# A change to a kernel

A Trainium2 kernel in raw Bass. Each change is traced through the code before it is run; then its result is given, and at the end why.

## The inputs

From the reference program:

~~~python
D_MODEL = 1024
BATCH = 1
SEQ = 256
DEPTH = 2
D_MIX = D_MODEL
ATT_HEADS = 8
ATT_HD = 64
D_ATT = ATT_HEADS * ATT_HD
D_CONV = 256
CONV_GROUPS = 4
CONV_K = 31
D_RNN = 256
RNN_BLOCKS = 4
RNN_BD = D_RNN // RNN_BLOCKS
RNN_CONV_K = 4
RG_C = 8.0
Q_BLOCK = 128
EPS = 1e-6
Q0, Q1 = 0, D_ATT
K0, K1 = Q1, Q1 + D_ATT
V0, V1 = K1, K1 + D_ATT
F0, F1 = V1, V1 + ATT_HEADS
C0, C1 = F1, F1 + 2 * D_CONV
R0, R1 = C1, C1 + D_RNN
G0, G1 = R1, R1 + D_RNN
N_IN = G1
PEER_HEADS = 8
N_KEYS = 128
N_EXPERTS = N_KEYS * N_KEYS
D_KEY = 256
D_HALF = D_KEY // 2
TOPK = 16
TOK_CHUNK = 128
GRID_W = 64
CTX_LEN = 256
N_EVEN = (DEPTH + 1) // 2
N_ODD = DEPTH // 2
MIX_WIDTH = D_MODEL
DA_HEADS = 4
DA_DK = 64
DA_DV = 2 * DA_DK
MLA_HEADS = 4
MLA_NOPE = 128
MLA_ROPE = 64
MLA_V = 128
MLA_Q_LORA = 256
MLA_KV_LORA = 128
EV_IN = 3 * DA_HEADS * 2 * DA_DK + MLA_Q_LORA + MLA_KV_LORA + MLA_ROPE
NA_HEADS = 16
NA_DH = 64
NA_KH = 8
NA_KW = 16
D_FF = -(-8 * D_MODEL // (3 * 256)) * 256
def setup_inputs(seed=0):
    out = dict(first_inputs(seed))
    for name, value in second_inputs(seed + 1).items():
        if name != "x":
            out[name + "_2"] = value
    return out
def setup_inputs(seed=0):
    import zlib
    import numpy as np
    out = dict(_drawn_inputs(seed))
    spreads = {}
    factors = {'norm1_g': 4.226,
     'conv_dw_b': 3.557,
     'conv_ln_g': 5.264,
     'conv_ln_b': 5.631,
     'rg_b_r': 8.0,
     'rg_b_i': 8.0,
     'norm2_g': 4.131,
     'final_g': 5.522,
     'norm_mix_g_2': 3.751,
     'da_q_g_2': 7.094,
     'da_k_g_2': 8.0,
     'da_lq1_2': 64.0,
     'da_lk1_2': 64.0,
     'da_lq2_2': 8.0,
     'da_lk2_2': 8.0,
     'da_out_g_2': 3.143,
     'mla_q_a_g_2': 8.0,
     'mla_kv_a_g_2': 8.0,
     'mla_q_g_2': 8.0,
     'mla_k_g_2': 8.0,
     'mla_kr_g_2': 8.0,
     'na_q_g_2': 8.0,
     'na_k_g_2': 8.0,
     'na_rpb_2': 7.107}
    for name, (base, spread) in spreads.items():
        noise = np.random.default_rng([zlib.crc32(name.encode()), seed]).standard_normal(out[name].shape)
        drawn = base * np.exp(spread * noise) if base else spread * noise
        out[name] = __import__('jax').numpy.asarray(drawn.astype(out[name].dtype))
    for name, factor in factors.items():
        out[name] = (out[name] * factor).astype(out[name].dtype)
    return out
~~~

## The kernel

This version passes the check below. Parts that the changes do not touch are left out, as marked.

~~~python
import math
from contextlib import ExitStack
import numpy as np
import concourse.bass as bass
from concourse import mybir
F32 = mybir.dt.float32
F32R = mybir.dt.float32r
BF16 = mybir.dt.bfloat16
U32 = mybir.dt.uint32
ALU = mybir.AluOpType
ACT = mybir.ActivationFunctionType
AXX = mybir.AxisListType.X
P = 128
D = 1024
C = D // P
T = 256
# ... lines 17 to 33 left out
N_IN, N_OUT, N_WQ = 20, 8, 16
# ... lines 35 to 37 left out
N1 = N_IN + N_OUT + N_WQ + N_PEER
# ... lines 39 to 44 left out
PROJ = [16, 24]
MOD0 = L * N1
SB = [MOD0, MOD0 + PROJ[0] + N_OUT + N_FIN + N_FOUT]
# ... lines 48 to 54 stand in the diff
CONST = {}
_at = 0
for _name, _w in ([(f"{n}{l}", w) for l in range(L) for n, w in (
# ... lines 58 to 60 left out
        [("gfin", C), ("cc", 2 * C), ("daq", 1), ("dak", 1), ("lq", 2), ("lk", 2), ("dao", 1),
         ("mqa", 2), ("mkva", 1), ("mqn", 1), ("mqr", 1), ("mk", 1), ("mkr", 1), ("naq", 1), ("nak", 1),
         ("pick", 2), ("ident", P), ("ones", P), ("half", P), ("rot", P),
# ... lines 64 to 75 left out
def weight_stream(i):
    out = []
    for l in range(L):
# ... lines 79 to 85 left out
        for kind, q, _ in PHASES:
# ... lines 87 to 105 left out
def constants(i):
# ... lines 107 to 163 left out
    half = 32
# ... lines 165 to 202 left out
def build(nc, wts, mod_d, cst_d, keys_d, mla_d, bias_d, x_d, ctx_d, out_d, stop_after=None):
    ctx = ExitStack()
    with ctx:
# ... lines 206 to 208 left out
        def S(name):
            if name not in sems:
                sems[name] = ctx.enter_context(nc.semaphore(name))
            return sems[name]
# ... lines 213 to 218 left out
        HR = nc.alloc_sbuf_tensor_at("HR", [P, 2, C, T2], F32R, offset=at_hr)
        HA = nc.alloc_sbuf_tensor_at("HA", [P, 2 * C * T2], F32, offset=at_hr)
        Hh, Hl = HR[:, 0], HR[:, 1]
# ... lines 222 to 234 left out
        bank = [ctx.enter_context(nc.psum_tensor(f"bank{i}", [P, 512], F32)) for i in range(8)]
        XS = slice(T, T2)
        def k(name, a=0, b=None):
            at, w = CONST[name]
            return K[:, at + a:at + (w if b is None else b)]
# ... lines 240 to 265 left out
        mixT = area(C, T)
# ... lines 267 to 270 left out
        Pm = [area(3 * P) for _ in range(2)]
# ... lines 272 to 277 left out
        qs = [area(T) for _ in range(2)]
        w1 = area(P)
        g0 = top[0]
        def half(n):
            return area(n // 2).bitcast(BF16)
        if12h = half(2 * T).rearrange("p (a b) -> p a b", a=2)
        gpart = half(3 * T).rearrange("p (a b) -> p a b", a=3)
        grest = area(T)
        Boh = [half(BT * EQ).rearrange("p (a b c) -> p a b c", b=EQ, c=2) for _ in range(2)]
        Bg = [half(3 * BT * EQ).rearrange("p (d a b c) -> p d a b c", d=3, b=EQ, c=2) for _ in range(2)]
# ... lines 288 to 295 left out
        ohb = half(2 * 8 * 16 * 16)
        top[0] -= 8 * 16 * 16
        Aoh = [half(BT * P).rearrange("p (a b c) -> p a b c", b=P, c=2) for _ in range(2)]
        iotar = half(2 * P).rearrange("p (a b) -> p a b", b=2)
# ... lines 300 to 307 left out
        sqg = [area(2, T2) for _ in range(2)]
# ... lines 309 to 315 left out
        def macc(b):
            return bank[7 if b < MODS[1][0] else 2 if b < MODS[2][0] else 5]
        def mturn(b):
            return bank[4 if b < MODS[1][0] else 3 if b < MODS[2][0] else 6]
        mlaw = area(24 * P, at=hi0).rearrange("p (a b) -> p a b", b=P)
        top[0] = hi0 + C * T2 + 4 * C
        AT = [area(4, P) for _ in range(2)]
        sqd = [area(T2) for _ in range(2)]
# ... lines 324 to 327 left out
        hid, sg = area(KF, T2, at=0), [area(T2) for _ in range(2)]
        qN, kN, vN = area(C, T, at=0), area(C, T2), area(4, D)
        NB = 4
        nab = [area(2, T) for _ in range(NB)]
# ... lines 332 to 335 left out
        MIX = (((0, 1), (2, 3), (4, 5), (6,), (7,)), ((0, 1), (2, 3), (4, 5, 6), (7,)))
        MIX_AT = ((28, 29, 30, 31, 33), (41, 49, 61, 65))
# ... lines 338 to 347 stand in the diff
            _n = MULS[name_][1]
        def squares_of(name):
            if name[0] == "n":
                return sq1
            return {"fin": mixT, "c0": sq2[:, :, 0:T], "a0": sq2[:, :, XS], "f1": sq2[:, :, 0:T]}.get(name, sq2)
        NORMS = ["n1.0", "n2.0", "n1.1", "n2.1", "c0", "fin", "a0", "f0", "a1", "f1"]
# ... lines 354 to 364 left out
        one2, half2 = k("ones", 0, 2), k("half").rearrange("p (a b) -> p a b", b=64)[:, :, 0]
        rope_tiles = [raw[:, i, :] for i in (0, 1, 2, 3, 4, 5, 6, 7, 11)] + [raw2[:, 2 * h + 1, :] for h in range(4)]
        block = ctx.enter_context(nc.Block())
        def slot_value(i, it=0):
            return 16 * (i // RAW + 1) + 16 * (R // RAW) * it
        @block.sync
        def _(sp):
            sp.dma_start(K[:], cst_d).then_inc(S("const_in"), 16)
            sp.dma_start(X[:, :, XS], x_d.rearrange("(c p) t -> p c t", p=P)).then_inc(S("x_in"), 16)
# ... lines 374 to 388 left out
            sp.dma_start(out_d.rearrange("(c p) t -> p c t", p=P), X[:, :, XS]).then_inc(S("out"), 16)
            sp.wait_ge(S("out"), 16)
        @block.tensor
# ... lines 392 to 397 stand in the diff
            def rest(i, it=0):
                pe.wait_ge(S("lo_done"), i + 1 + R * it)
                return Wl[:, i % SPL]
            def norm_sums(name, first, count):
# ... lines 402 to 404 left out
                for c in range(first, first + count):
                    pe.wait_ge(S("norm_sq"), C * NORMS.index(name) + c + 1)
# ... lines 407 to 410 left out
            def norm_spread(name):
                pe.wait_ge(S("norm_ri"), NORMS.index(name) + 1)
# ... lines 413 to 424 stand in the diff
                    m = mm(out, w[:, c, :], mh[:, c, :], False, c == C - 1)
                m.then_inc(S("tile_done"), 1)
            def wide(w, half):
                return w[:, 4 * half:4 * half + 4, :].rearrange("p a b -> p (a b)")
            def value_tile(i, j, tts, first, ready=None):
                w = high(i)
                xs = [slice(first + tt * P, first + (tt + 1) * P) for tt in range(tts)]
                for tt in range(tts):
                    if j == 0:
                        ready(tt)
                    for kk in range(2):
                        mm(bank[tt][:, :], Hh[:, 2 * j + kk, xs[tt]], wide(w, kk), j == 0 and kk == 0, False)
                        mm(bank[tt][:, :], Hl[:, 2 * j + kk, xs[tt]], wide(w, kk), False, False)
                w = rest(i)
                for tt in range(tts):
                    for kk in range(2):
                        m = mm(bank[tt][:, :], Hh[:, 2 * j + kk, xs[tt]], wide(w, kk), False, j == 3 and kk == 1)
# ... lines 442 to 450 left out
            def mod_block(l, b):
                if b not in [a for a, _ in MODS]:
                    mod_turn(l, b - 1)
                for half in range(2):
                    for h in range(2):
                        n = 4 * (MODB * l + b) + 2 * half + h
                        pe.wait_ge(S(f"mod_in{n % MSLOT}"), 16 * (n // MSLOT + 1))
                        for u in range(4):
                            m = mm(macc(b)[32 * u:32 * u + 32, half * T:(half + 1) * T], csp[:, 4 * h + u, :],
# ... lines 460 to 467 left out
            Hx = (Hh[:, :, XS], Hl[:, :, XS])
            Hw = (Hh, Hl)
            pe.wait_ge(S("const_in"), 16)
            pe.wait_ge(S("lam_prod"), 1)
            mm(bank[6][:, 0:2], k("ones"), col[:, 60:62], True, True).then_inc(S("lam_mm"), 1)
            for l in range(L):
                t0 = l * N1
                norm_sums(f"n1.{l}", 0, C)
                norm_spread(f"n1.{l}")
                pe.wait_ge(S("csil"), 1)
                pe.wait_ge(S("norm_rt"), NORMS.index(f"n1.{l}") + 1)
                mod_block(l, 0)
                for m_ in range(16):
                    if m_ >= 4:
                        pe.wait_ge(S("proj_ev"), N_EV * l + m_ - 3)
                    feature_tile(t0 + m_, bank[m_ % 4][:, 0:T], *Hx,
                                 ready=None if m_ else lambda c: SPLITS[f"n1.{l}"][0] + c // 2 + 1)
                    if m_ == 1:
                        pe.wait_ge(S("h_mul"), MULS[f"n1.{l}"][1])
# ... lines 487 to 509 left out
                for n in range(4):
                    value_tile(t0 + 16 + n, n, 2, T, lambda tt: pe.wait_ge(S("proj_ev"), N_EV * l + 13 + tt))
# ... lines 512 to 517 left out
                pe.wait_ge(S("mod_out"), 3 * l + 1)
# ... lines 519 to 522 left out
                    mm(b[:, 0:P], qT[po, hc, 0:P], kT[po, hc, 0:P], True, True)
                    mm(b[:, P:3 * P], qT[po, hc, P:T], kT[po, hc, :], True, True).then_inc(S("att_mm"), 1)
                head_scores(0)
# ... lines 526 to 531 stand in the diff
                        pe.wait_ge(S("pt_ev"), HEADS * l + g + 1)
                        if hc >= 2:
                            pe.wait_ge(S("y_ev"), 4 * l + hc - 1)
# ... lines 535 to 546 left out
                    if h in MOD_HEADS:
                        mod_block(l, MOD_HEADS[h])
                    if h == HEADS:
                        pe.wait_ge(S("conv_done"), l + 1)
                        pe.wait_ge(S("y_ev"), 4 * l + 3)
                        for c in range(2):
                            m = mm(bank[0][:, 0:T], k("ones"), yconv[:, c, :], c == 0, c == 1)
                        m.then_inc(S("ln_sum"), 1)
                    if h == HEADS + 1:
                        pe.wait_ge(S("ln_sq"), l + 1)
                        for c in range(2):
                            m = mm(bank[0][:, 0:T], k("ones"), sqc[:, c, :], c == 0, c == 1)
# ... lines 559 to 575 stand in the diff
                for j in range(N_WQ + 1):
                    if j < N_WQ:
                        if j >= 2:
                            pe.wait_ge(S("qs_ev"), N_WQ * l + j - 1)
                        feature_tile(t0 + N_IN + N_OUT + j, bank[j % 2][:, 0:T], *Hx,
                                     ready=None if j else lambda c: SPLITS[f"n2.{l}"][0] + c // 2 + 1)
# ... lines 582 to 592 left out
                p0 = t0 + N_IN + N_OUT + N_WQ
                pe.wait_ge(S("mod_out"), 3 * l + 3)
                for i in range(4):
                    mm(bank[4 + i][:, :], zerob[:, 0:P], zerow, True, False)
                for pi, (kind, q, qb) in enumerate(PHASES):
                    base = p0 + pi * EQ
                    def tile(s, it=0, kind=kind, q=q, base=base):
                        if kind == "u":
                            pe.wait_ge(S("h_ev"), NKEY * l + q * EQ + s + 1 + R * it)
                            feature_tile(base + s, bank[s % 2][:, 0:T], *Hx, it)
                            return
                        gh, gl = Hh[:, s % MV, 0:T], Hl[:, s % MV, 0:T]
# ... lines 605 to 623 left out
                    if pi == 1:
# ... lines 625 to 634 left out
                        for i, what in enumerate(GATED_U1):
# ... lines 636 to 655 left out
                            m = nc.tensor.transpose(bank[n][:, a * T + tt * P:a * T + (tt + 1) * P],
                                                    acc[:, n // 2, tt, c0:c0 + P], ident)
                    m.then_inc(S("acc_tp"), 1)
# ... lines 659 to 664 stand in the diff
                if j - first >= 4:
                    pe.wait_ge(S("gn_out"), j - 3)
                for n in range(srcs):
# ... lines 668 to 675 left out
            def token_spread(t, out, ri):
                pe.wait_ge(S("tn_ri"), t + 1)
                for tb in range(4):
                    m = mm(out[:, tb * P:(tb + 1) * P], ri[:, 2 * tb:2 * tb + 1].broadcast_to([P, P]), ident, True, True)
                m.then_inc(S("tn_bc"), 1)
            def rope_turn(r_):
# ... lines 682 to 685 left out
                mm(bank[7][:, 0:T], k("rot"), rope_tiles[r_][:, XS], True, True).then_inc(S("rope_mm"), 1)
# ... lines 687 to 698 left out
            for l in range(L):
# ... lines 700 to 702 left out
                b4 = b3 + N_FIN
                xs = slice(0, T2) if l == 0 else XS
                w_ = T2 if l == 0 else T
# ... lines 706 to 713 stand in the diff
                            if i >= 4:
                                pe.wait_ge(S("pj_ev"), i - 3)
                            feature_tile(b1 + i, bank[i % 4][:, :], *Hw, ready=None if i else lambda c: SPLITS["a0"][0] + c + 1)
# ... lines 717 to 719 left out
                        if 0 <= j < 11:
                            group_sum(j, 0, 2 if j == 8 else 1, k("half") if j < 8 else k("ones"), T2)
                    pe.wait_ge(S("mla_in"), 16)
                    pe.wait_ge(S("gn_out"), 11)
                    for o in range(16):
# ... lines 725 to 735 left out
                        if o - 1 in MLA_AT:
                            j = MLA_AT.index(o - 1)
# ... lines 738 to 740 left out
                        if o - 3 in MLA_AT:
                            j = MLA_AT.index(o - 3)
                            pe.wait_ge(S("gn_out"), G_MLA + j)
                            token_spread(j, bank[6], grr8[j % 2])
                        if o in ROPE_AT:
                            rope_turn(ROPE_AT.index(o))
# ... lines 747 to 766 left out
                    for n in range(34):
                        if n + 1 < 32:
                            scores(n + 1)
                        if n >= 2:
                            g = n - 2
                            hh, qt = g // 4, g % 4
                            if hh >= 2 and qt == 0:
                                pe.wait_ge(S("o_ev"), hh - 1)
# ... lines 775 to 780 stand in the diff
                            h = n - 18
                            pe.wait_ge(S("u_exp"), 15)
                            token_sum(G_DA + h, bank[1][:, 8 * h:8 * h + 8], sqd[h % 2].unsqueeze(1), 1)
# ... lines 784 to 790 left out
                else:
                    for i in range(24):
                        if 4 <= i < 16:
                            pe.wait_ge(S("pj_ev"), 32 + i - 3)
                        if i < 8:
                            feature_tile(b1 + i, bank[i % 4][:, 0:T], *Hx, ready=None if i else lambda c: SPLITS["a1"][0] + c + 1)
                        elif i < 16:
                            if i == 8:
                                pe.wait_ge(S("h_out"), SPLITS["a1"][1])
                            feature_tile(b1 + i, bank[i % 4][:, :], *Hw)
                        else:
                            value_tile(b1 + i, i % 4, 4, 0, lambda tt, i=i: pe.wait_ge(S("pj_ev"), 32 + i - 3 + tt))
                        j = i - 3
                        if 0 <= j < 16:
# ... lines 805 to 810 stand in the diff
                        if n >= 34:
                            pe.wait_ge(S("u_sc"), n - 32 - 1)
                        mm(bank[2 * (n % 2)][:, :], qN[po, h // 2, qt * P:(qt + 1) * P], kN[po, h // 2, :], True, True)\
                            .then_inc(S("u_mm"), 1)
                    scores(32)
                    for n in range(32, 66):
                        if n + 1 < 64:
                            scores(n + 1)
                        if n >= 34:
# ... lines 820 to 822 left out
                            po = slice(64 * (h % 2), 64 * (h % 2) + 64)
                            if hc >= 2 and h % 2 == 0 and qt == 0:
# ... lines 825 to 830 stand in the diff
                for m_ in range(C):
                    if m_ >= 4:
                        pe.wait_ge(S("res_ev"), 2 * C * l + m_ - 3)
                    feature_tile(b2 + m_, bank[m_ % 4][:, 0:w_], *Hf,
# ... lines 835 to 850 stand in the diff
                        pe.wait_ge(S("mv_lo"), L * NKEY + KF * l + n + 1)
                        for kk in range(2):
                            for m_ in range(4):
                                o, b = bank[4 * (1 - half) + m_][:, 0:w_], 2 * (n % MV) + kk
                                mm(o, w[:, 4 * kk + m_, :], Hh[:, b, 0:w_], j == 0 and kk == 0, False)
                                mm(o, w[:, 4 * kk + m_, :], Hl[:, b, 0:w_], False, False)
                        w = rest(b4 + n)
                        for kk in range(2):
                            for m_ in range(4):
                                m = mm(bank[4 * (1 - half) + m_][:, 0:w_], w[:, 4 * kk + m_, :], Hh[:, 2 * (n % MV) + kk, 0:w_],
                                       False, j == KF // 2 - 1 and kk == 1)
                        m.then_inc(S("tile_done"), 1)
                        if l == 0 and half and 4 <= j < 8:
# ... lines 864 to 866 left out
        def _(act):
# ... lines 868 to 870 left out
            def norm_root(name):
                j, n = NORMS.index(name), 2 * blocks_of(name)
# ... lines 873 to 876 left out
            def hi(upto, it=0):
                while hi_next[0] <= min(upto, (NTILES if stop_after is None else stop_after) - 1):
# ... lines 879 to 881 left out
                    nc.scalar.copy(Wh[:, i % SPL], ring[:, i % RAW]).then_inc(S("hi_done"), 1)
                    hi_next[0] += 1
            def split_high(name, srcs):
                for n, (o, x_) in enumerate(srcs):
                    if name[0] != "m":
                        act.wait_ge(S("h_mul"), MULS[name][0] + n + 1)
                    nc.scalar.copy(o, x_).then_inc(S("h_hi"), 1)
            def value_evac(group, out, tt, tts, tile, sem):
# ... lines 890 to 893 left out
                nc.scalar.copy(out, bank[tt][:, :]).then_inc(S(sem), 1)
# ... lines 895 to 898 left out
            def mod_evac(l, b):
                act.wait_ge(S("mod_mm"), 4 * (MODB * l + b + 1))
                after(act, S("mod_tp"), MODB * l + b - 1)
                nc.scalar.copy(mstage[b % 2], macc(b)[:, :].rearrange("p (a b) -> p a b", a=2)).then_inc(S("mod_ev"), 1)
            for _i in range(2):
                nc.scalar.copy(col[:, 90 + _i:91 + _i], eps[:, :]).then_inc(S("h_ev"), 1)
# ... lines 905 to 907 left out
            for l in range(L):
                for c in range(0, C, 2):
                    if l:
                        act.wait_ge(S("peer_out"), 4 * (l - 1) + c // 2 + 1)
                    norm_square(f"n1.{l}", X[:, :, XS], c, 2)
                norm_root(f"n1.{l}")
                split_high(f"n1.{l}", [(Hh[:, c:c + 2, XS], sq1[:, c:c + 2, :]) for c in (0, 2, 4, 6)])
# ... lines 915 to 957 left out
                for n in range(4):
# ... lines 959 to 962 left out
                            value_evac(l, vtok[:, tt, :], tt, 2, l * N1 + 19, "proj_ev")
                    hi(l * N1 + 16 + n + LEAD)
# ... lines 965 to 970 stand in the diff
                        if h >= 2:
                            act.wait_ge(S("pt_mm"), HEADS * l + h - 1)
# ... lines 973 to 978 left out
                    if h - 1 in MOD_HEADS:
                        mod_evac(l, MOD_HEADS[h - 1])
                    if 1 <= h <= HEADS:
# ... lines 982 to 985 left out
                        nc.scalar.copy(PT[g % 2][:, :], bank[6 + g % 2][:, 0:3 * P]).then_inc(S("pt_ev"), 1)
                    if h >= 2:
                        g = h - 2
# ... lines 989 to 1008 stand in the diff
                        act.wait_ge(S("tile_done"), l * N1 + N_IN + m_ + 1)
                        hi(l * N1 + N_IN + m_ + LEAD)
                    if m_ >= 1:
                        act.wait_ge(S("op_ev"), N_OUT * l + m_)
                        norm_square(f"n2.{l}", X[:, :, XS], m_ - 1, 1)
                norm_root(f"n2.{l}")
                split_high(f"n2.{l}", [(Hh[:, c:c + 2, XS], sq1[:, c:c + 2, :]) for c in (0, 2, 4, 6)])
                mod_evac(l, 11)
                for j in range(N_WQ):
                    act.wait_ge(S("tile_done"), l * N1 + N_IN + N_OUT + j + 1)
                    if j >= 2:
                        act.wait_ge(S("s_mm"), N_WQ * l + j - 1)
                    if j == 0:
                        act.wait_ge(S("h_out"), SPLITS[f"n2.{l}"][1])
                    nc.scalar.copy(qs[j % 2][:, :], bank[j % 2][:, 0:T]).then_inc(S("qs_ev"), 1)
                    hi(l * N1 + N_IN + N_OUT + j + LEAD)
                p0 = l * N1 + N_IN + N_OUT + N_WQ
                for pi, (kind, q, qb) in enumerate(PHASES):
# ... lines 1027 to 1031 left out
                    def h_high(s, it, q, base):
                        act.wait_ge(S("tile_done"), base + s - MV + 1 + R * it)
                        act.wait_ge(S("setup"), 1)
                        nc.scalar.copy(Hh[:, s % MV, 0:T], GH[q % 2][:, bass.ds(it * R + s, 1), :]
# ... lines 1036 to 1052 left out
                    if q >= 2:
                        act.wait_ge(S("tile_done"), p0 + (PHASES.index(("v", q - 2, None)) + 1) * EQ)
# ... lines 1055 to 1069 left out
                for half in range(2):
                    nc.scalar.copy(acc[:, half, 0, :], bank[4 + half][:, :]).then_inc(S("acc_first"), 1)
            norm_root("c0")
            for c in range(0, C, 2):
                act.wait_ge(S("peer_out"), 4 * (L - 1) + c // 2 + 1)
                norm_square("fin", X[:, :, XS], c, 2)
            norm_root("fin")
            def squares(j, srcs, width, bufs=2):
                if j >= 2:
                    act.wait_ge(S("gn_ss"), j - 1)
                for n, s_ in enumerate(srcs):
# ... lines 1081 to 1091 left out
            def mix_high(l, p):
                cs = MIX[l][p]
                xs_ = slice(0, T2) if l == 0 else XS
                nc.scalar.copy(Hh[:, cs[0]:cs[-1] + 1, xs_], mix2[:, cs[0]:cs[-1] + 1, xs_]).then_inc(S("h_hi"), 1)
# ... lines 1096 to 1101 left out
            def norm_shift(l, name, sh):
                for n, (c, s_) in enumerate(pieces_of(name)):
                    act.wait_ge(S("h_mul"), MULS[name][0] + n + 1)
                    xs = slice(s_ * T, (s_ + 1) * T)
                    nc.scalar.activation(Hh[:, c, xs], sq2[:, c, xs], ACT.Identity, bias=modv[l][:, sh * C + c, s_:s_ + 1])\
                        .then_inc(S("h_hi"), 1)
            for l in range(L):
# ... lines 1109 to 1124 left out
                if l == 0:
                    srcs = [[raw[:, i, :]] for i in range(8)] + [[raw[:, 8, :], raw[:, 9, :]], [raw[:, 10, :]], [raw[:, 11, :]]]
                    counts = [64] * 8 + [256, 128, 64]
                    for i in range(16):
                        if i < 15:
                            act.wait_ge(S("tile_done"), b1 + i + 1)
                        if i < 12:
                            nc.scalar.copy(raw[:, i, :], bank[i % 4][:, :]).then_inc(S("pj_ev"), 1)
# ... lines 1133 to 1141 left out
                    for o in range(16):
# ... lines 1143 to 1146 left out
                        if o < 12:
                            nc.scalar.copy(raw2[:, o, :], bank[o % 4][:, :]).then_inc(S("pj_ev"), 1)
# ... lines 1149 to 1155 left out
                    for n in range(34):
# ... lines 1157 to 1170 left out
                        if n >= 2:
                            g = n - 2
                            if g % 4 == 3:
                                act.wait_ge(S("u_pv"), g + 1)
                                nc.scalar.copy(mix2[:, g // 4, :], bank[6 + (g // 4) % 2][:, :]).then_inc(S("o_ev"), 1)
# ... lines 1176 to 1190 left out
                else:
                    for i in range(24):
                        if i < 16 or i % 4 < 3:
                            act.wait_ge(S("tile_done"), b1 + i + 1)
                        if i < 8:
                            nc.scalar.copy(qN[:, i, :], bank[i % 4][:, 0:T]).then_inc(S("pj_ev"), 1)
                        elif i < 16:
                            nc.scalar.copy(kN[:, i - 8, :], bank[i % 4][:, :]).then_inc(S("pj_ev"), 1)
# ... lines 1199 to 1208 left out
                    for n in range(32, 66):
# ... lines 1210 to 1217 left out
                        if n >= 34:
                            g = n - 2
                            if g % 4 == 3:
                                hc = (g - 32) // 4
                                act.wait_ge(S("u_pv"), g + 1)
                                nc.scalar.copy(mix2[:, hc, XS], bank[6 + hc % 2][:, 0:T]).then_inc(S("o_ev"), 1)
# ... lines 1224 to 1246 left out
                for n in range(KF):
                    act.wait_ge(S("tile_done"), max(b4, b4 + n - MV + 1))
                    j, b = n % (KF // 2), 2 * (n % MV)
                    nc.scalar.copy(Hh[:, b:b + 2, 0:w_], hid[:, 2 * j:2 * j + 2, 0:w_]).then_inc(S("mv_hi"), 1)
# ... lines 1251 to 1255 left out
        def _(dve):
            v = nc.vector
            order = [0]
# ... lines 1259 to 1264 left out
            def mod_add(l, a, b):
                dve.wait_ge(S("mod_tp"), MODB * l + b)
                v.tensor_tensor(modv[l][:, 4 * a:4 * b, :], mturn(a)[:, 8 * a:8 * b].rearrange("p (a b) -> p a b", b=2),
                                k(f"mb{l}", 4 * a, 4 * b).unsqueeze(2).broadcast_to([P, 4 * (b - a), 2]), ALU.add)\
                    .then_inc(S("mod_out"), 1)
            lo_next = [0]
            def lo(upto, it=0):
                while lo_next[0] <= min(upto, (NTILES if stop_after is None else stop_after) - 1):
# ... lines 1273 to 1279 left out
                    v.tensor_tensor(Wl[:, i % SPL], ring[:, i % RAW], Wh[:, i % SPL], ALU.subtract).then_inc(S("lo_done"), 1)
                    lo_next[0] += 1
            def split_low(name, srcs):
                for n, (o, x_, h_) in enumerate(srcs):
                    dve.wait_ge(S("h_hi"), SPLITS[name][0] + n + 1)
                    v.tensor_tensor(o, x_, h_, ALU.subtract).then_inc(S("h_out"), 1)
# ... lines 1286 to 1291 left out
            def norm_split(name, x, gains):
                norm_inverse(name)
                for p in range(5):
# ... lines 1295 to 1299 left out
                    if p >= 1:
                        c = 2 * (p - 1)
                        dve.wait_ge(S("h_hi"), SPLITS[name][0] + p)
                        v.tensor_tensor(Hl[:, c:c + 2, XS], sq1[:, c:c + 2, :], Hh[:, c:c + 2, XS], ALU.subtract)\
                            .then_inc(S("h_out"), 1)
# ... lines 1305 to 1327 left out
            for l in range(L):
                t0 = l * N1
# ... lines 1330 to 1349 left out
                lo(t0 + 3 + LEAD)
# ... lines 1351 to 1358 left out
                lo(t0 + 5 + LEAD)
# ... lines 1360 to 1377 left out
                def gate_bias(i):
                    dve.wait_ge(S("bc_mm"), 5 * l + i + 2)
                    src = bank[6 - i % 2][:, :].rearrange("p (a b) -> p a b", a=2)
                    mk = k("mask").unsqueeze(1).broadcast_to([P, 2, P])
# ... lines 1382 to 1414 left out
                v.tensor_tensor(mixT[:, 6:8, :], hs[:, :, :], gateG[:, :, :], ALU.mult).then_inc(S("rnn_out"), 1)
                lo(t0 + N_IN - 2 + LEAD)
                gate_bias(2)
                lo(t0 + N_IN - 1 + LEAD)
# ... lines 1419 to 1424 stand in the diff
                        if h >= 2:
                            dve.wait_ge(S("att_exp"), HEADS * l + h - 1)
# ... lines 1427 to 1435 left out
                    if h >= 1:
# ... lines 1437 to 1447 left out
                        if g == HEADS - 1:
                            dve.wait_ge(S("ln_sum"), l + 1)
                            for c in range(2):
# ... lines 1451 to 1464 stand in the diff
                    v.tensor_tensor(X[:, m_, XS], X[:, m_, XS], bank[m_ % 4][:, 0:T], ALU.add).then_inc(S("op_ev"), 1)
                norm_split(f"n2.{l}", X[:, :, XS], k(f"g2_{l}"))
# ... lines 1467 to 1472 left out
                for j in range(N_WQ):
                    if j == 2:
                        mod_add(l, *MODS[2])
                    lo(t0 + N_IN + N_OUT + j + LEAD)
# ... lines 1477 to 1483 left out
                p0 = t0 + N_IN + N_OUT + N_WQ
                def beside():
                    lo(lo_next[0])
                for tt in range(2):
                    for h in range(PH):
                        seq(v.tensor_tensor(cand.rearrange("p (a b) -> p a b", a=16),
                                            v12[:, tt, 2 * h, :].unsqueeze(2).broadcast_to([P, 16, 16]),
                                            v12[:, tt, 2 * h + 1, :].unsqueeze(1).broadcast_to([P, 16, 16]), ALU.add))
# ... lines 1492 to 1494 left out
                seq(v.tensor_copy(ssf.unsqueeze(2), svf[:, :, 0:1]))
                v.tensor_tensor(svf, svf, ssf.unsqueeze(2).broadcast_to([P, 16, 16]), ALU.subtract).then_inc(S("sv_sub"), 1)
                lo_next[0] = p0 + U_POOL
                beside()
                v.tensor_copy(iota16, k("iota", 0, 16).unsqueeze(2).broadcast_to([P, 16, 2]))
# ... lines 1500 to 1509 left out
                for side in range(2):
                    seq(v.tensor_copy(keyd, keys[:, :, side, :].unsqueeze(3).broadcast_to([P, 16, 16, 2])))
                    seq(v.tensor_tensor(oh, rankb[:, side, :].rearrange("p (a c) -> p a c", c=2).unsqueeze(2).broadcast_to([P, P, 16, 2]),
                                        iota16.unsqueeze(1).broadcast_to([P, P, 16, 2]), ALU.is_equal))
                    beside()
                    seq(v.tensor_tensor(ohk, ohk, keyd.rearrange("p a b c -> p a (b c)").unsqueeze(2).broadcast_to([P, 16, 8, 32]),
# ... lines 1516 to 1529 left out
                v.tensor_tensor(g4, g4, ssum.unsqueeze(3).broadcast_to([P, 2, 8, 16]), ALU.mult).then_inc(S("gate_ready"), 1)
                lo(p0 + EQ + R - 1)
                for tt in range(2):
# ... lines 1533 to 1536 left out
                    seq(v.tensor_tensor(grest[:, ts], b[:, 0:P], gpart[:, 0, ts], ALU.subtract))
# ... lines 1538 to 1540 left out
                v.tensor_copy(iotar, k("iota").unsqueeze(2).broadcast_to([P, P, 2])).then_inc(S("iota_half"), 1)
# ... lines 1542 to 1615 left out
                for half in range(2):
                    v.tensor_copy(acc[:, half, 1, :], bank[6 + half][:, :]).then_inc(S("acc_second"), 1)
# ... lines 1618 to 1622 left out
            def make_gains(l):
                dve.wait_ge(S("mod_out"), 3 * L)
# ... lines 1625 to 1627 left out
            def norm_scaled(l, name, gains, sh):
                norm_inverse(name)
                pieces = pieces_of(name)
                for n in range(len(pieces) + 2):
# ... lines 1632 to 1637 left out
                    if n >= 2:
                        c, s_ = pieces[n - 2]
                        xs = slice(s_ * T, (s_ + 1) * T)
                        dve.wait_ge(S("h_hi"), SPLITS[name][0] + n - 1)
                        v.scalar_tensor_tensor(out=Hl[:, c, xs], in0=sq2[:, c, xs], scalar=modv[l][:, sh * C + c, s_:s_ + 1],
                                               in1=Hh[:, c, xs], op0=ALU.add, op1=ALU.subtract).then_inc(S("h_out"), 1)
# ... lines 1644 to 1661 left out
            def rope(r_):
# ... lines 1663 to 1667 left out
                v.tensor_tensor(t_[:, XS], rtmp[0], rtmp[1], ALU.add).then_inc(S("rope_out"), 1)
                dve.wait_ge(S("rope_out"), r_ + 1)
            def mix_low(l, p):
                cs = MIX[l][p]
                xs_ = slice(0, T2) if l == 0 else XS
                dve.wait_ge(S("h_hi"), SPLITS[f"m{2 + l}"][0] + p + 1)
                v.tensor_tensor(Hl[:, cs[0]:cs[-1] + 1, xs_], mix2[:, cs[0]:cs[-1] + 1, xs_], Hh[:, cs[0]:cs[-1] + 1, xs_],
                                ALU.subtract).then_inc(S("h_out"), 1)
# ... lines 1676 to 1682 left out
            for l in range(L):
# ... lines 1684 to 1691 left out
                if l == 0:
# ... lines 1693 to 1713 left out
                    for n in range(33):
# ... lines 1715 to 1723 left out
                        if n >= 1:
# ... lines 1725 to 1729 left out
                            if g < 16:
# ... lines 1731 to 1733 left out
                                v.scalar_tensor_tensor(out=p[:, 0, 0:nk], in0=p[:, 0, 0:nk], scalar=col[:, a0:a0 + 1],
                                                       in1=p[:, 1, 0:nk], op0=ALU.mult, op1=ALU.subtract).then_inc(S("u_p"), 1)
# ... lines 1736 to 1788 left out
                for half in range(2):
# ... lines 1790 to 1796 left out
                    dve.wait_ge(S("tile_done"), b4 + (half + 1) * (KF // 2))
# ... lines 1798 to 1801 left out
        def _(pool):
# ... lines 1803 to 1815 left out
            for l in range(L):
# ... lines 1817 to 1821 left out
                pool.wait_ge(S("h_out"), SPLITS[f"m{l}"][1])
# ... lines 1823 to 1826 left out
            pool.wait_ge(S("h_out"), SPLITS["a0"][1])
# ... lines 1828 to 1847 left out
~~~

## The check

Each version is built for the chip and then run in the instruction-level simulator with its race detector on. The run must end, and the outputs must be finite and agree with the reference within bounds. A version can fail by a data race, a semaphore race, a deadlock, NaN or inf, wrong values, a read of memory that it has not written, or a refusal by the build. The simulator fills memory that was never written with NaN and refuses most reads of bytes that still belong to an earlier tile.

## Change 1, to the kernel above

~~~diff
--- before.py
+++ after.py
@@ -48,7 +48,7 @@
 NTILES = SB[1] + PROJ[1] + N_OUT + N_FIN + N_FOUT
 MODB = 12
 MODS = [(0, 7), (7, 10), (10, 12)]
-MOD_HEADS = {1: 7, 4: 8, 7: 9}
+MOD_HEADS = {1: 7, 3: 8, 5: 9}
 MSLOT = 4
 U_POOL = 28
 POOL_TILES = [(l * N1 + N_IN + N_OUT, l * N1 + N_IN + N_OUT + N_WQ + U_POOL) for l in range(L)]
@@ -338,10 +338,12 @@
         OUT_RES = 4 * C
         SPLITS = {}
         _n = 0
-        for name_, pieces in (("n1.0", 4), ("m0", 2), ("n2.0", 4), ("n1.1", 4), ("m1", 2), ("n2.1", 4),
+        for name_, pieces in (("n1.0", 4), ("m0", 4), ("n2.0", 4), ("n1.1", 4), ("m1", 4), ("n2.1", 4),
                               ("c0", 8), ("a0", 8), ("m2", 5), ("f0", 16), ("a1", 16), ("m3", 4), ("f1", 8)):
             SPLITS[name_] = (_n, _n + pieces)
             _n += pieces
+        MIX_PARTS = ((6, 7), (0, 1, 2), (3,), (4, 5))
+        OUT_ORDER = [c for p in MIX_PARTS for c in p]
         MULS, _n = {}, 0
         for name_ in ("n1.0", "n2.0", "n1.1", "n2.1", "c0", "a0", "f0", "a1", "f1"):
             MULS[name_] = (_n, _n + SPLITS[name_][1] - SPLITS[name_][0])
@@ -392,6 +394,11 @@
         def _(pe):
             def mm(out, lhsT, rhs, first, last):
                 return nc.tensor.matmul(out, lhsT, rhs, start=first, stop=last)
+            onesb = k("ones").bitcast(BF16)
+            onesw = onesb.unsqueeze(1).broadcast_to([P, 2, 2 * P])
+            def keep_clock(n, b):
+                for _ in range(n):
+                    mm(b[:, :], onesb[:, 0:P], onesw, True, True)
             def high(i, it=0):
                 pe.wait_ge(S("hi_done"), i + 1 + R * it)
                 return Wh[:, i % SPL]
@@ -413,12 +420,12 @@
                 for tb in range(blocks_of(name)):
                     m = mm(spread_bank(name)[:, tb * P:(tb + 1) * P], rr8[:, 2 * tb:2 * tb + 1].broadcast_to([P, P]), ident, True, True)
                 m.then_inc(S("norm_bc"), 1)
-            def feature_tile(i, out, mh, ml, it=0, ready=None):
+            def feature_tile(i, out, mh, ml, it=0, ready=None, order=range(C)):
                 w = high(i, it)
-                for c in range(C):
+                for n, c in enumerate(order):
                     if ready:
                         pe.wait_ge(S("h_out"), ready(c))
-                    mm(out, w[:, c, :], mh[:, c, :], c == 0, False)
+                    mm(out, w[:, c, :], mh[:, c, :], n == 0, False)
                     mm(out, w[:, c, :], ml[:, c, :], False, False)
                 w = rest(i, it)
                 for c in range(C):
@@ -526,6 +533,8 @@
                 for h in range(HEADS + 2):
                     if h + 1 < HEADS:
                         head_scores(h + 1)
+                    if h < 2:
+                        keep_clock(4 + h, bank[3])
                     if h >= 2:
                         g = h - 2
                         po, hc = slice(64 * (g % 2), 64 * (g % 2) + 64), g // 2
@@ -559,17 +568,19 @@
                         m.then_inc(S("ln_var"), 1)
                 mod_turn(l, 9)
                 mod_block(l, 10)
-                pe.wait_ge(S("y_ev"), 4 * (l + 1))
-                pe.wait_ge(S("ln_out"), 2 * (l + 1))
-                pe.wait_ge(S("rnn_out"), l + 1)
-                pe.wait_ge(S("h_out"), SPLITS[f"m{l}"][1])
+                keep_clock(10, bank[7])
                 for m_ in range(N_OUT):
+                    if m_ == 3:
+                        pe.wait_ge(S("mod_out"), 3 * l + 2)
                     if m_ >= 4:
                         pe.wait_ge(S("op_ev"), N_OUT * l + m_ - 3)
-                    feature_tile(t0 + N_IN + m_, bank[m_ % 4][:, 0:T], *Hx)
+                    feature_tile(t0 + N_IN + m_, bank[m_ % 4][:, 0:T], *Hx, order=OUT_ORDER,
+                                 ready=None if m_ else lambda c: SPLITS[f"m{l}"][0] + 1 + [c in p for p in MIX_PARTS].index(True))
                     if m_ >= 2:
                         norm_sums(f"n2.{l}", m_ - 2, 1)
+                keep_clock(4, bank[4])
                 norm_sums(f"n2.{l}", C - 2, 2)
+                keep_clock(3, bank[4])
                 norm_spread(f"n2.{l}")
                 mod_block(l, 11)
                 pe.wait_ge(S("keys_in"), 16 * (l + 1))
@@ -659,6 +670,7 @@
             norm_sums("c0", 0, C)
             norm_spread("c0")
             norm_sums("fin", 0, C)
+            keep_clock(26, bank[5])
             norm_spread("fin")
             def group_sum(j, first, srcs, ones_, width):
                 pe.wait_ge(S("gn_sq"), j + 1)
@@ -706,8 +718,11 @@
                 if l == 0:
                     norm_sums("a0", 0, C)
                 else:
+                    keep_clock(6, bank[4])
                     norm_sums("a1", 4, 4)
+                keep_clock(3, bank[4])
                 norm_spread(f"a{l}")
+                keep_clock(8, bank[0])
                 if l == 0:
                     for i in range(16):
                         if i < 12:
@@ -775,6 +790,8 @@
                             vals = vda if hh < 4 else vml
                             apply_unit(g, 2 if qt < 2 else 4, bank[6 + hh % 2][:, qt * P:(qt + 1) * P],
                                        lambda i, vals=vals, h=hh % 4: vals[:, i, h * P:(h + 1) * P])
+                        if n == 1:
+                            keep_clock(7, bank[7])
                         if 1 <= n <= 32:
                             transpose_unit(n - 1, 2 if (n - 1) % 4 < 2 else 4)
                         if 18 <= n < 22:
@@ -805,6 +822,7 @@
                             group_sum(G_NA + j, G_NA, 1, k("half"), T if j < 8 else T2)
                     pe.wait_ge(S("gn_out"), G_NA + 16)
                     pe.wait_ge(S("pj_ev"), 32 + 24)
+                    keep_clock(4, bank[1])
                     def scores(n):
                         h, qt = (n - 32) // 2, n % 2
                         po = slice(64 * (h % 2), 64 * (h % 2) + 64)
@@ -825,6 +843,8 @@
                                 pe.wait_ge(S("o_ev"), 8 + hc - 1)
                             apply_unit(g, 4, bank[6 + hc % 2][po, qt * P:(qt + 1) * P],
                                        lambda i, h=h: vN[:, i, h * HD:(h + 1) * HD])
+                        if n == 33:
+                            keep_clock(6, bank[1])
                         if 33 <= n <= 64:
                             transpose_unit(n - 1, 4)
                 Hf = (Hh[:, :, xs], Hl[:, :, xs])
@@ -835,16 +855,22 @@
                                  ready=None if m_ else lambda c: SPLITS[f"m{2 + l}"][0] + 1 + [c in p for p in MIX[l]].index(True))
                     if m_ >= 2:
                         norm_sums(f"f{l}", m_ - 2, 1)
+                keep_clock(4, bank[4])
                 norm_sums(f"f{l}", C - 2, 2)
+                keep_clock(3, bank[4])
                 norm_spread(f"f{l}")
+                keep_clock(8, bank[0])
                 for m_ in range(KF):
                     if m_ >= 2:
                         pe.wait_ge(S("hid"), KF * l + m_ - 1)
                     for g in range(2):
                         feature_tile(b3 + 2 * m_ + g, bank[2 * (m_ % 2) + g][:, 0:w_], *Hf,
                                      ready=None if m_ or g else lambda c: SPLITS[f"f{l}"][0] + (2 - l) * (c + 1))
+                keep_clock(17, bank[4])
                 pe.wait_ge(S("hid"), KF * (l + 1))
                 for half in range(2):
+                    if half:
+                        keep_clock(16 if l == 0 else 9, bank[0])
                     for j in range(KF // 2):
                         n = half * (KF // 2) + j
                         w = high(b4 + n)
@@ -965,6 +991,9 @@
                     if n == 0:
                         mod_evac(l, 5)
                 mod_evac(l, 6)
+                def mix_high(p):
+                    cs = MIX_PARTS[p]
+                    nc.scalar.copy(Hh[:, cs[0]:cs[-1] + 1, XS], mixT[:, cs[0]:cs[-1] + 1, :]).then_inc(S("h_hi"), 1)
                 for h in range(HEADS + 2):
                     if h < HEADS:
                         act.wait_ge(S("att_mx"), HEADS * l + h + 1)
@@ -989,20 +1018,25 @@
                         if g % 2:
                             act.wait_ge(S("pv_mm"), HEADS * l + g + 1)
                             nc.scalar.copy(mixT[:, g // 2, :], bank[(g // 2) % 2][:, 0:T]).then_inc(S("y_ev"), 1)
+                    if h == 6:
+                        act.wait_ge(S("rnn_out"), l + 1)
+                        mix_high(0)
                     if h == HEADS:
                         act.wait_ge(S("ln_cen"), l + 1)
                         nc.scalar.activation(sqc[:, :, :], cen[:, :, :], ACT.Square).then_inc(S("ln_sq"), 1)
+                        act.wait_ge(S("y_ev"), 4 * l + 3)
+                        mix_high(1)
                 act.wait_ge(S("ln_var"), l + 1)
                 nc.scalar.activation(rt[:, 0:T], bank[0][:, 0:T], ACT.Sqrt, bias=eps[:, :], scale=1.0 / 256)\
                     .then_inc(S("ln_root"), 1)
+                act.wait_ge(S("y_ev"), 4 * (l + 1))
+                mix_high(2)
                 act.wait_ge(S("ln_z"), l + 1)
                 for c in range(2):
                     nc.scalar.activation(mixT[:, 4 + c, :], cen[:, c, :], ACT.Silu, bias=k(f"lb{l}", c, c + 1))\
                         .then_inc(S("ln_out"), 1)
-                act.wait_ge(S("rnn_out"), l + 1)
-                act.wait_ge(S("y_ev"), 4 * (l + 1))
                 act.wait_ge(S("ln_out"), 2 * (l + 1))
-                split_high(f"m{l}", [(Hh[:, c:c + 4, XS], mixT[:, c:c + 4, :]) for c in (0, 4)])
+                mix_high(3)
                 mod_evac(l, 10)
                 for m_ in range(N_OUT + 1):
                     if m_ < N_OUT:
@@ -1419,6 +1453,11 @@
                 gate_bias(3)
                 mod_add(l, *MODS[0])
                 dve.wait_ge(S("bc_ev"), 5 * (l + 1))
+                def mix_low(p):
+                    cs = MIX_PARTS[p]
+                    dve.wait_ge(S("h_hi"), SPLITS[f"m{l}"][0] + p + 1)
+                    v.tensor_tensor(Hl[:, cs[0]:cs[-1] + 1, XS], mixT[:, cs[0]:cs[-1] + 1, :], Hh[:, cs[0]:cs[-1] + 1, XS],
+                                    ALU.subtract).then_inc(S("h_out"), 1)
                 for h in range(HEADS + 1):
                     if h < HEADS:
                         dve.wait_ge(S("att_mm"), HEADS * l + h + 1)
@@ -1451,14 +1490,18 @@
                                 m = v.scalar_tensor_tensor(out=cen[:, c, :], in0=bank[0][:, 0:T], scalar=-1.0 / 256,
                                                            in1=yconv[:, c, :], op0=ALU.mult, op1=ALU.add)
                             m.then_inc(S("ln_cen"), 1)
-                mod_add(l, *MODS[1])
+                    if h == 7:
+                        mix_low(0)
+                mix_low(1)
+                mix_low(2)
                 dve.wait_ge(S("ln_root"), l + 1)
                 seq(v.reciprocal(rs[:, 0:T], rt[:, 0:T]))
                 for c in range(2):
                     m = v.scalar_tensor_tensor(out=cen[:, c, :], in0=cen[:, c, :], scalar=k(f"lg{l}", c, c + 1),
                                                in1=rs[:, 0:T], op0=ALU.mult, op1=ALU.mult)
                 m.then_inc(S("ln_z"), 1)
-                split_low(f"m{l}", [(Hl[:, c:c + 4, XS], mixT[:, c:c + 4, :], Hh[:, c:c + 4, XS]) for c in (0, 4)])
+                mix_low(3)
+                mod_add(l, *MODS[1])
                 for m_ in range(N_OUT):
                     lo(t0 + N_IN + m_ + LEAD)
                     dve.wait_ge(S("tile_done"), l * N1 + N_IN + m_ + 1)
~~~

### Trace

1. Hunks, in order.
 - `MOD_HEADS` becomes {1:7, 3:8, 5:9}.
 - `SPLITS` gives m0 and m1 four pieces. `MIX_PARTS` = (6,7),(0,1,2),(3,),(4,5), and `OUT_ORDER` = 6,7,0,1,2,3,4,5.
 - `keep_clock(n, b)` writes all of PSUM bank b with bf16 matmuls.
 - `feature_tile` gains `order`.
 - The head loop gets `keep_clock(4 + h, bank[3])` for h = 0, 1.
 - Before the output projection, PE loses its waits on `y_ev`, `ln_out`, `rnn_out` and the full `h_out`. It gains `keep_clock(10, bank[7])`, a `mod_out` wait at m_ = 3, and per-chunk `ready` in tile 0.
 - Other `keep_clock` calls touch banks 4, 5, 0, 7 and 1 in the norms, attention and FFN.
 - ACT replaces one `split_high` by `mix_high(0..3)`, at h = 6, at h = 8, after the Sqrt, and after the Silu.
 - DVE replaces `split_low` by `mix_low(0..3)` and moves `mod_add(l, *MODS[1])` behind `mix_low(3)`.

2. `keep_clock` operands. `k("ones")` is 128 fp32 wide, so the bitcast gives 256 bf16 elements. The rhs is [P, 2, 256], 512 columns, which is one bank of output and within the limit. The bf16 halves of 1.0 are 0 and 1.0, both finite. `const_in` is waited on before the first layer. Whether the builder accepts a 3-D rhs against a 2-D output is not visible in the printed lines; the counts agree.

3. Bank 3 in the head loop. Does the dummy overwrite live data? The earlier user is projection tile 15. PE has passed `mod_out >= 3l+1`, which DVE posts after its recurrent work. The turns of blocks 7, 8 and 9 also use bank 3. The first is `mod_turn(l, 7)` inside `mod_block(l, 8)`, now at h = 3, after the dummies at h = 0 and 1. No turned data is lost.

4. Modulation timing. `mod_block(l, 7)` is at h = 1, 8 at h = 3, 9 at h = 5. ACT evacuates at h = 2, 4, 6. `mod_turn(l, 9)` then follows the loop. `mod_add(MODS[1])` reads `mturn(7)` = bank 3 and posts `mod_out` 3l+2. Output tile m_ = 3 is the first writer of bank 3 after it, and it waits for exactly that value. Since m_ = 0 needs only `mix_low(3)`, which DVE runs before `mod_add`, no cycle arises.

5. Counts of the split. For l = 0, n1.0 has 4 pieces, so m0 spans 4 to 8. `ready(c)` gives 5 for c = 6,7; 6 for c = 0,1,2; 7 for c = 3; 8 for c = 4,5. `mix_low(p)` waits `h_hi >= 4+p+1` and increments `h_out` once. ACT issues `mix_high(0..3)` in the same order. The counts agree, and the pool's `SPLITS[f"m{l}"][1]` follows the table.

6. Deadlock between ACT and DVE. DVE at h = 7 waits for `mix_high(0)`, which ACT runs at h = 6 after `rnn_out`, posted before the head loop. ACT's h = 6 needs `att_mx` 7, posted by DVE at h = 6. At h = 8 ACT waits `y_ev` 4l+3, its own copy of hc = 2 at that same h (g = 8 - 2 = 6 is even, so the copy was at h = 7, g = 5). `mix_low(2)` waits for `mix_high(2)`, behind `ln_var`, which PE posts at h = 9 after `ln_sq`. DVE's `ln_cen` work precedes it. The chain terminates.

7. Chunk data. `mix_high(1)` reads mixT 0..2, written by `y_ev` 1..3. `mix_high(2)` waits for the fourth. `mix_high(3)` waits `ln_out`. `mix_high(0)` waits `rnn_out`, which covers mixT 6:8. The inputs are ordered.

8. PSUM destinations of output tile 0. The removed waits also protected `bank[0]`. Who used it last? At h = 9, PE writes the variance there: `mm(bank[0][:, 0:T], k("ones"), sqc[:, c, :], ...)`, then `ln_var`. ACT reads it: `nc.scalar.activation(rt[:, 0:T], bank[0][:, 0:T], ACT.Sqrt, ...)` and posts `ln_root`. Formerly PE's `ln_out` wait came behind `ln_z`, hence behind `ln_root`.
 Now PE runs `mod_turn(l, 9)`, `mod_block(l, 10)`, ten dummies on bank 7, then tile 0 with out = `bank[0][:, 0:T]`. Its first matmul is c = 6, start=True, and waits `h_out >= 5`.

9. Does value 5 imply the Sqrt? It is posted by `mix_low(0)` in DVE's h = 7 trip, from `mix_high(0)` in ACT's h = 6 trip; both precede the variance matmul. Value 6, for c = 0,1,2, comes from `mix_high(1)` at ACT's h = 8, also before the Sqrt. Value 7 is the first that depends on `mix_high(2)`, issued after it. So ten matmuls (c = 6,7,0,1,2, high and low) write bank 0 with no `h_out` order against the ACT read.

10. Could another wait supply the order? `high(i)` needs `hi_done` for tile t0+20. ACT's last `hi` before the heads reaches t0+19+LEAD, and the next printed one follows output tile 0 itself, so the conversion must be older. The low half is similar, through `lo(t0 + N_IN - 1 + LEAD)`, and `rest` comes after the ten matmuls anyway. `mod_turn(l, 9)` can need only the evacuation of block 9, at ACT's h = 6. The printed `mod_in` wait in `mod_block(l, 10)` concerns a DMA. Some lines of these helpers are left out, but ACT's next modulation evacuation, block 10, comes after the Sqrt and needs block 10's matmuls first. The dummies only take time; they signal nothing. The PSUM page of the Trainium skill states that a TensorE write and a ScalarE read of one bank and quadrant at once is a collision error, and that engines need semaphores between them.

11. Bank 7 dummies: PT of g = 7 was read before `pt_ev`, awaited at h = 9. Tile m_ = 1 in bank 1 is behind all of tile 0, including `y_ev` 4 through value 7. These hold.

12. Remaining dummies. In FFN, bank 0 for half 1 follows the `hid` wait. Bank 1 at n = 33 lies outside the score banks 0 and 2, and earlier evacuations are covered by `pj_ev`. Bank 7 at n = 1 precedes its first attention output at hh = 1. Bank 4 and 5 uses near norms depend on left-out bank choices.

13. Weighing. Counts, inputs and the moved `mod_add` hold. The unordered pair is PE's start matmul into bank 0 against ACT's Sqrt read of the variance, already in layer 0. A lucky schedule may keep the values right, but no semaphore orders them. The forecast is that the race detector reports this PSUM conflict first.

Verdict before the run: it fails with a data race (chance of passing: 12 in 100).

### Result

The version failed with a data race.

~~~text
PsumBankConflict: PSUM bank conflict (core 0): PE WRITE(bank0) and the earlier Activation READ(bank0) both use PSUM bank 0, partitions 0-31, and nothing orders them: the earlier instruction is Activation instruction #105 and engine PE is only synchronized with Activation instructions through #102.
Prior Instruction I-18207 : ACT Activation wait:S[ln_var]>=1 out=[dt.float32@arena_set+20480:[[24976, 128], [1, 256]]] in=[dt.float32@bank0_set:[[512, 128], [1, 256]], dt.float32@eps_set:[[1, 128], [1, 1]], 0.00390625, 0] func=ActivationFunctionType.Sqrt  update:S[ln_root]++1
Current Instruction I-1105 :  PE Matmult wait:S[h_out]>=5 out=[dt.float32@bank0_set:[[512, 128], [1, 256]]] in=[dt.float32r@HR_49_set+3328:[[8192, 128], [1, 256]], dt.float32r@Wh_set+768:[[4096, 128], [1, 128]]] start_tensor_calc=True stop_tensor_calc=False tile_size=(128, 128) tile_position=(0, 0) 
~~~

## Trying a fix

Step 9 of the trace found this pair. The matmul waiting `h_out` >= 5 is tile 0's first, for chunk 6; the Sqrt into `rt` is Activation #105, and PE knows Activation only through #102. PE needs a wait that counts the Sqrt itself, `ln_root`, before tile 0 writes bank 0.

~~~diff
--- before.py
+++ after.py
@@ -570,4 +570,5 @@
                 mod_block(l, 10)
                 keep_clock(10, bank[7])
+                pe.wait_ge(S("ln_root"), l + 1)
                 for m_ in range(N_OUT):
                     if m_ == 3:
~~~

`ln_root` rises once per layer, on completion of the Sqrt, so `l + 1` puts its bank 0 read before tile 0. PE has already posted `ln_var`, and the Sqrt needs nothing from the output projection, so no cycle arises. The dummies still run before the wait, and the split by chunks stays. The remaining risk is a second conflict from dummies in banks 1, 4, 5 or 7, whose other users are partly left out. That keeps the odds below certainty. Chance of passing: 80 in 100.

The patched version passed the check.

The run confirms the cure in the simulator, with no second fault; the patched version was not run on a chip. The wait counts the bank 0 reader's own increment, so it adds no more order than this conflict needs. It gives up the overlap of tile 0's first ten matmuls with the Sqrt. The dummies and the split by chunks stay. No other printed place calls for the same mend.

## Why change 1 failed

The rule that decides the case is that two engines' accesses to the same PSUM bank and quadrant need a semaphore between them; the PSUM page of the Trainium skill states it. Before the change, PE's `ln_out` wait supplied that order, through `ln_z` and DVE's `dve.wait_ge(S("ln_root"), l + 1)`.

On a chip. Harm is possible (not run): by that page, overlapping accesses raise `PSUM_COLLISION` and spoil reads. If the matmul lands first, it replaces the variance.

The trace in hindsight. The trace's forecast was right. Steps 8 and 9 decided it, and the count of ten matmuls in step 9 holds.

Step 6 is false where it puts the third `y_ev` copy "at that same h". The copy is at h = 7 (g = 5), as its own parenthesis says; the conclusion stands.

Step 3 rests on left-out recurrent lines, step 10 on an unseen `LEAD` and the body of `mod_turn`, and step 12 on left-out bank choices. The message settles step 10's doubt. The patched version keeps every `keep_clock`, so its pass settles the operand doubt of step 2 and, for the simulator only, the banks of steps 3, 11 and 12.

To carry over. When a coarse wait before a matmul group is replaced by per-chunk readiness waits, list what the old wait also ordered, in particular the last access to the output PSUM bank by another engine, and check that some wait ahead of the group's first write to that bank still implies that access's completion.
